# A change to a kernel

A Trainium2 kernel in Tile for eight cores. Each change is traced through the code before it is run; then its result is given, and at the end why.

## The inputs

From the reference program:

~~~python
D_MODEL = 1024
BATCH = 1
SEQ = 256
DEPTH = 2
MLSTM_HEADS = 4
MLSTM_QK_DIM = 128
MLSTM_V_DIM = 256
MLSTM_CHUNK = 64
CONV_K = 4
SB_HEADS = 16
SB_HEAD_DIM = D_MODEL // SB_HEADS
Q_BLOCK = 128
N_EXPERTS = 64
TOP_K = 8
N_GROUPS = 8
TOPK_GROUPS = 4
EXPERT_FF = 128
SHARED_FF = 256
ROUTED_SCALE = 2.5
EPS = 1e-6
MLSTM_QK = MLSTM_HEADS * MLSTM_QK_DIM
MLSTM_V = MLSTM_HEADS * MLSTM_V_DIM
SB_WIDTH = SB_HEADS * SB_HEAD_DIM
IN_WIDTH = 2 * MLSTM_QK + 2 * MLSTM_V + 2 * MLSTM_HEADS + 3 * SB_WIDTH + 2 * D_MODEL
kernel_name = 'hybrid_mlstm_stickbreak_moe'
_drawn_inputs = setup_float32
def setup_float32(seed: int = 0) -> dict:
    key = jax.random.key(0)
    ks = jax.random.split(key, 24)
    nrm = lambda k, shape, sc: jax.random.normal(k, shape, jnp.float32) * sc
    E, F, FS = N_EXPERTS, EXPERT_FF, SHARED_FF
    return {
        'x': nrm(ks[0], (BATCH, SEQ, D_MODEL), 1.0),
        'c': nrm(ks[1], (BATCH, D_MODEL), 1.0),
        'ada_w': nrm(ks[2], (DEPTH, D_MODEL, 6 * D_MODEL), 0.5 * D_MODEL ** -0.5),
        'ada_b': nrm(ks[3], (DEPTH, 6 * D_MODEL), 0.02),
        'norm1_w': 1.0 + nrm(ks[4], (DEPTH, D_MODEL), 0.05),
        'w_in': nrm(ks[5], (DEPTH, D_MODEL, IN_WIDTH), D_MODEL ** -0.5),
        'conv_w': nrm(ks[6], (DEPTH, CONV_K, 2 * MLSTM_QK), CONV_K ** -0.5),
        'conv_b': nrm(ks[7], (DEPTH, 2 * MLSTM_QK), 0.02),
        'm_igate_b': nrm(ks[8], (DEPTH, MLSTM_HEADS), 0.1),
        'm_fgate_b': 3.0 + nrm(ks[9], (DEPTH, MLSTM_HEADS), 0.5),
        'm_norm_w': 1.0 + nrm(ks[10], (DEPTH, MLSTM_V), 0.05),
        'w_proj_a': nrm(ks[11], (DEPTH, MLSTM_V, D_MODEL), MLSTM_V ** -0.5),
        'w_proj_b': nrm(ks[12], (DEPTH, SB_WIDTH, D_MODEL), SB_WIDTH ** -0.5),
        'w_out': nrm(ks[13], (DEPTH, D_MODEL, D_MODEL), D_MODEL ** -0.5),
        'norm2_w': 1.0 + nrm(ks[14], (DEPTH, D_MODEL), 0.05),
        'router_w': nrm(ks[15], (DEPTH, D_MODEL, E), D_MODEL ** -0.5),
        'router_b': nrm(ks[16], (DEPTH, E), 0.01),
        'w_gate': nrm(ks[17], (DEPTH, E, D_MODEL, F), D_MODEL ** -0.5),
        'w_up': nrm(ks[18], (DEPTH, E, D_MODEL, F), D_MODEL ** -0.5),
        'w_down': nrm(ks[19], (DEPTH, E, F, D_MODEL), F ** -0.5),
        'sh_gate': nrm(ks[20], (DEPTH, D_MODEL, FS), D_MODEL ** -0.5),
        'sh_up': nrm(ks[21], (DEPTH, D_MODEL, FS), D_MODEL ** -0.5),
        'sh_down': nrm(ks[22], (DEPTH, FS, D_MODEL), FS ** -0.5),
        'final_norm_w': 1.0 + nrm(ks[23], (D_MODEL,), 0.05),
    }
def setup_float32(seed=0):
    import zlib
    import numpy as np
    out = dict(_drawn_inputs(seed))
    spreads = {}
    factors = {'conv_b': 4.56, 'm_igate_b': 64.0}
    for name, (base, spread) in spreads.items():
        noise = np.random.default_rng([zlib.crc32(name.encode()), seed]).standard_normal(out[name].shape)
        drawn = base * np.exp(spread * noise) if base else spread * noise
        out[name] = __import__('jax').numpy.asarray(drawn.astype(out[name].dtype))
    for name, factor in factors.items():
        out[name] = (out[name] * factor).astype(out[name].dtype)
    return out
def setup_inputs():
    return {k: jnp.asarray(v).astype(jnp.bfloat16) for k, v in setup_float32(0).items()}
~~~

## The kernel

This version passes the check below. Parts that the changes do not touch are left out, as marked.

~~~python
from concourse import mybir
import concourse.bass as bass
F32 = mybir.dt.float32
BF = mybir.dt.bfloat16
AF = mybir.ActivationFunctionType
ALU = mybir.AluOpType
W8 = ("core_a", "core_b", "hbm")
G = [list(range(8))]
EPS = 1e-6
NEG = -1e30
def input_shard_spec():
    return {
        "c": (None, W8),
        "ada_w": (None, W8, None),
        "w_proj_a": (None, None, W8),
        "w_proj_b": (None, None, W8),
        "w_out": (None, W8, None),
        "m_norm_w": (None, W8),
        "w_gate": (None, W8, None, None),
        "w_up": (None, W8, None, None),
        "w_down": (None, W8, None, None),
        "sh_gate": (None, None, W8),
# ... lines 23 to 25 left out
def kernel(tc, ins, outs):
    nc = tc.nc
    V, A, T, P = nc.vector, nc.scalar, nc.tensor, nc.gpsimd
    out = outs[0].ap()
    E = mybir.EngineType
    LNEXP = "natural_log_exp_and_others"
    SILU = "silu_and_others"
    pid = nc.partition_id()
    hd = pid // 2
    half = pid % 2
    def gate(load, on):
        tc.add_manual_dep(
            load.ins, on.ins.name,
            mybir.DependencyInfo(mybir.DependencyClass.Sync, mybir.DependencyReason.DATA),
            reason="bulk load window",
        )
# ... lines 42 to 46 left out
    ):
        wpool = tc.sbuf_pool(name="wts", bufs=1)
        wp = wpool.__enter__()
        def ps(shape, dt=F32, tag="ps"):
            return pp.tile(shape, dt, name="ps", tag=tag)
        def wk(name, shape, dt=F32, bufs=1, tag=None):
            return sp.tile(shape, dt, name=name, tag=tag or name, bufs=bufs)
        ada = [{}, {}]
        def load_ada(l, h):
            ada[l][h] = wp.tile([128, 2048], BF, name=f"ada{l}_{h}", tag=f"ada_{l * h}_{h}")
            return nc.sync.dma_start(out=ada[l][h][:], in_=ins["ada_w"][l, :, h * 2048 : (h + 1) * 2048])
        BLK = dict(q=0, k=512, v=1024, o=2048, sq=3080, sk=4104, sv=5128, ga=6152, gb=7176)
        win = [{}, {}]
        def load_win(l, nm):
            w = ins["w_in"]
            if nm == "if":
                t = wp.tile([128, 8, 8], BF, name="w_if", tag="w_if")
                src = w[l, :, 3072:3080]
            elif nm == "v":
                t = wp.tile([128, 8, 256], BF, name="w_v", tag="w_v")
                src = w[l, :, bass.ds(hd * 256 + BLK[nm], 256)]
            else:
                t = wp.tile([128, 8, 128], BF, name=f"w_{nm}", tag=f"w_{nm}")
                base = hd if nm in ("q", "k") else pid
                src = w[l, :, bass.ds(base * 128 + BLK[nm], 128)]
            win[l][nm] = t
            return nc.sync.dma_start(out=t[:], in_=src.rearrange("(p k) c -> p k c", k=8))
        proj = [{}, {}]
        def load_proj(l, nm):
            if nm == "w_out":
                t = wp.tile([128, 1024], BF, name="w_out", tag=f"w_out{l}")
                r = nc.sync.dma_start(out=t[:], in_=ins["w_out"][l])
            else:
                t = wp.tile([128, 8, 128], BF, name=nm, tag=f"{nm}{l}")
                r = nc.sync.dma_start(out=t[:], in_=ins[nm][l].rearrange("(r p) c -> p r c", p=128))
            proj[l][nm] = t
            return r
        moe = [{}, {}]
        def load_exp(l, e):
            g = wp.tile([128, 8, 128], BF, name="wg", tag="wg", bufs=9)
            u = wp.tile([128, 8, 128], BF, name="wu", tag="wu", bufs=9)
            d = wp.tile([128, 1024], BF, name="wd", tag="wd", bufs=9)
            r = nc.sync.dma_start(out=g[:], in_=ins["w_gate"][l, e].rearrange("(p k) c -> p k c", k=8))
            nc.sync.dma_start(out=u[:], in_=ins["w_up"][l, e].rearrange("(p k) c -> p k c", k=8))
            nc.sync.dma_start(out=d[:], in_=ins["w_down"][l, e])
            moe[l][e] = (g, u, d)
            return r
        shd_t = cp.tile([128, 2, 1024], BF, name="shd_t")
        shw = [None, None]
        def load_shared(l):
            t = wp.tile([128, 8, 64], BF, name="shgu", tag=f"shgu{l}")
            r = nc.sync.dma_start(out=t[:, :, 0:32], in_=ins["sh_gate"][l].rearrange("(p k) c -> p k c", k=8))
            nc.sync.dma_start(out=t[:, :, 32:64], in_=ins["sh_up"][l].rearrange("(p k) c -> p k c", k=8))
            nc.sync.dma_start(out=shd_t[0:32, l, :], in_=ins["sh_down"][l])
            shw[l] = t
            return r
        A.preload_act_table_set(LNEXP)
        c_sb = cp.tile([128, 1], BF, name="c_sb")
        load_ada(0, 0)
        nc.scalar.dma_start(out=c_sb[:], in_=ins["c"][:, :].rearrange("o p -> p o"))
        x_nat = wp.tile([128, 2, 1024], BF, name="x_nat", tag="ada_1_1")
        nc.sync.dma_start(out=x_nat[:], in_=ins["x"][0].rearrange("(i t) d -> t i d", t=128))
        nw = cp.tile([128, 5, 8], BF, name="nw")
        nc.sync.dma_start(out=nw[:, 0:2, :], in_=ins["norm1_w"][:, :].rearrange("l (p r) -> p l r", r=8))
        adab = cp.tile([128, 12, 8], BF, name="adab")
# ... lines 112 to 115 left out
        x_own = cp.tile([32, 1024], BF, name="x_own")
        fz = cp.tile([128, 512], BF, name="fz")
        V.memset(fz[:], 0.5)
        def fill(n):
            if n:
                pf = ps([128, 512])
                for _ in range(n):
                    T.matmul(pf[:], lhsT=fz[:, 0:128], rhs=fz[:], start=True, stop=True)
        epst = cp.tile([128, 1], F32, name="epst")
        V.memset(epst[:], EPS)
        identf = cp.tile([128, 128], F32, name="identf")
# ... lines 127 to 131 left out
        ident = cp.tile([128, 128], BF, name="ident")
        V.tensor_copy(ident[:], identf[:])
        rows = cp.tile([32, 128], BF, name="rows")
        V.memset(rows[:], 0.0)
        mdiag = cp.tile([128, 256], F32, name="mdiag")
        V.memset(mdiag[:], 0.0)
        ntri = cp.tile([128, 128], F32, name="ntri")
        V.memset(ntri[:], -1.0)
        sel = cp.tile([8, 8, 128], BF, name="sel")
        V.memset(sel[:].rearrange("p a b -> p (a b)"), 1.0)
        triu = cp.tile([128, 128], F32, name="triu")
# ... lines 143 to 147 left out
        mneg = cp.tile([128, 128], BF, name="mneg")
# ... lines 149 to 165 left out
        skz = [cp.tile([128, 256], BF, name=f"skz{i}") for i in range(2)]
        svz = [cp.tile([128, 2, 128], BF, name=f"svz{i}") for i in range(2)]
# ... lines 168 to 170 left out
        shid = cp.tile([128, 256], BF, name="shid")
        P.memset(shid[:], 0.0)
        qk_pad = cp.tile([128, 2, 260], BF, name="qk_pad")
        P.memset(qk_pad[:].rearrange("p a b -> p (a b)"), 0.0)
        cf = cp.tile([128, 4], F32, name="cf")
# ... lines 176 to 179 left out
        chl = cp.tile([128, 2], BF, name="chl")
        V.tensor_copy(chl[:, 0:1], cf[:, 2:3])
        V.tensor_tensor(chl[:, 1:2], cf[:, 2:3], chl[:, 0:1], op=ALU.subtract)
        oinv = cp.tile([128, 128], BF, name="oinv")
        nones = cp.tile([128, 128], F32, name="nones")
        ones = cp.tile([128, 128], F32, name="ones")
        onesb = cp.tile([128, 1], BF, name="onesb")
        zrow = cp.tile([128, 256], F32, name="zrow")
        V.memset(oinv[:], 1.0 / 1024.0)
        V.memset(nones[:], -1.0)
        V.memset(ones[:], 1.0)
        V.memset(onesb[:], 1.0)
        V.memset(zrow[:], 0.0)
        V.memset(shd_t[:].rearrange("p a b -> p (a b)"), 0.0)
        def mod_mm(pst, idx, l, j, b):
            a = ada[l][j // 2]
            v = a[:, (j % 2) * 1024 : (j % 2) * 1024 + 1024].rearrange("k (p r) -> k r p", r=8)
            T.matmul(pst[:, idx, :], lhsT=v[:, b, :], rhs=chl[:], start=True, stop=True)
        fill(9)
        pm0 = ps([128, 16, 2])
        for j in (0, 1):
            for b in range(8):
                mod_mm(pm0, j * 8 + b, 0, j, b)
        m0 = cp.tile([128, 16], F32, name="m0")
        g_m0 = V.tensor_reduce(m0[:], pm0[:], axis=mybir.AxisListType.X, op=ALU.add)
        m0all = cp.tile([128, 8, 16], F32, name="m0all")
        with tc.collective(replica_groups=G, shared_outs=[m0all[:]], sems=1) as cc:
            (rs,) = cc.sems
            inc = cc.remote_dma_broadcast_einops(m0all[:], m0[:], remote_sem=rs, repeat="R p f -> S p R f")
            cc.wait_inc(rs, inc, acquire=[m0all[:]])
        gate(load_win(0, "sk"), g_m0)
        load_win(0, "if")
        cw, cb = ins["conv_w"], ins["conv_b"]
        for qk in range(2):
            off = qk * 512 + hd * 128
            nc.sync.dma_start(
                out=rows[qk * 10 : qk * 10 + 8, :],
                in_=cw[:, :, bass.ds(off, 128)].rearrange("l j c -> (l j) c"),
            )
            nc.sync.dma_start(out=rows[qk * 10 + 8 : qk * 10 + 10, :], in_=cb[:, bass.ds(off, 128)])
        nc.sync.dma_start(out=rows[20:22, :], in_=ins["m_norm_w"][:, :])
        ifb = cp.tile([128, 2, 8], BF, name="ifb")
        nc.sync.dma_start(
            out=ifb[:, 0, :], in_=ins["m_fgate_b"][:, :].rearrange("l h -> (l h)").partition_broadcast(128)
        )
        nc.sync.dma_start(
            out=ifb[:, 1, :], in_=ins["m_igate_b"][:, :].rearrange("l h -> (l h)").partition_broadcast(128)
        )
        for nm in ("q", "k", "v", "sv", "o", "ga", "gb"):
            load_win(0, nm)
        nc.sync.dma_start(out=x_own[:], in_=ins["x"][0, bass.ds(pid * 32, 32), :])
        load_ada(0, 1)
        load_ada(0, 2)
        nc.sync.dma_start(out=nw[:, 2:4, :], in_=ins["norm2_w"][:, :].rearrange("l (p r) -> p l r", r=8))
        nc.sync.dma_start(out=nw[:, 4, :], in_=ins["final_norm_w"].ap().rearrange("(p r) -> p r", r=8))
        rb = cp.tile([32, 2, 64], BF, name="rb")
        nc.sync.dma_start(
            out=rb[:].rearrange("p l e -> p (l e)"),
            in_=ins["router_b"][:, :].rearrange("l e -> (l e)").partition_broadcast(32),
        )
        rw = cp.tile([128, 2, 512], BF, name="rw")
        for l in range(2):
            nc.sync.dma_start(out=rw[:, l, :], in_=ins["router_w"][l].rearrange("(p s) e -> p (s e)", s=8))
        for nm in ("w_proj_b", "w_proj_a", "w_out"):
            load_proj(0, nm)
        load_shared(0)
        load_ada(1, 0)
        load_ada(1, 1)
        load_ada(1, 2)
        h1T = wk("h1T", [128, 256, 8], BF)
        ssq = cp.tile([128, 2], F32, name="ssq")
        rs0 = cp.tile([128, 2], F32, name="rs0")
        dg = cp.tile([128, 2, 2, 128], BF, name="dg")
        dgf = cp.tile([128, 2, 128], F32, name="dgf")
        for i in range(2):
            junk = wk("junk", [128, 1024], BF)
            A.activation(junk[:], x_nat[:, i, :], AF.Square, accum_out=ssq[:, i : i + 1])
        A.activation(rs0[:], ssq[:], AF.Ln, scale=1.0 / 1024, bias=epst[:])
        A.activation(rs0[:], rs0[:], AF.Exp, scale=-0.5)
        for i in range(2):
            V.tensor_scalar(dgf[:, i, :], identf[:], rs0[:, i : i + 1], None, op0=ALU.mult)
            V.tensor_copy(dg[:, i, 0, :], dgf[:, i, :])
            V.tensor_tensor(dg[:, i, 1, :], dgf[:, i, :], dg[:, i, 0, :], op=ALU.subtract)
        pxbs = []
        for bb in range(4):
            pxb = ps([128, 2, 256])
            for b2 in range(2):
                b = bb * 2 + b2
                for i in range(2):
                    xv = x_nat[:, i, :].rearrange("t (p r) -> t r p", r=8)[:, b, :]
                    o = pxb[:, b2, i * 128 : (i + 1) * 128]
                    T.matmul(o, lhsT=xv, rhs=dg[:, i, 0, :], start=True, stop=False)
                    T.matmul(o, lhsT=xv, rhs=dg[:, i, 1, :], start=False, stop=True)
            pxbs.append(pxb)
        nwf = cp.tile([128, 5, 8], F32, name="nwf")
        V.tensor_copy(nwf[:, 0:2], nw[:, 0:2])
        mod0 = cp.tile([128, 2, 8], F32, name="mod0")
# ... lines 277 to 281 left out
        ws0 = cp.tile([128, 8], F32, name="ws0")
# ... lines 283 to 293 left out
        cols = cp.tile([128, 32], F32, name="cols")
        ncb = cp.tile([128, 32], F32, name="ncb")
        cdiag = cp.tile([128, 2, 2, 4, 128], BF, name="cdiag")
        ifbo = cp.tile([128, 2, 2], F32, name="ifbo")
        rwf = cp.tile([128, 2, 8, 64], F32, name="rwf")
        rbf = cp.tile([32, 2, 64], F32, name="rbf")
        def build_cdiag(l):
            for qk in range(2):
                for j in range(4):
                    ci = qk * 10 + l * 4 + j
                    V.tensor_scalar(cdiag[:, l, qk, j, :], ident[:], cols[:, ci : ci + 1], None, op0=ALU.mult)
        def early_params():
            V.tensor_copy(
                ifbo[:],
                ifb[:].rearrange("p f (l h) -> p f l h", l=2)[:, :, :, bass.ds(hd, 1)].rearrange(
                    "p f l h -> p f (l h)"
                ),
            )
        def conv_params():
            pcol = ps([128, 32], BF)
            T.transpose(pcol[:], rows[:], ident[0:32, 0:32])
            V.tensor_copy(cols[:], pcol[:])
            V.tensor_scalar(ncb[:], cols[:], -1.0, None, op0=ALU.mult)
            build_cdiag(0)
        def late_params():
            V.tensor_copy(nwf[:, 2:5], nw[:, 2:5])
            V.tensor_copy(rwf[:].rearrange("p l s e -> p (l s e)"), rw[:].rearrange("p l f -> p (l f)"))
            V.tensor_copy(rbf[:], rb[:])
        early_params()
        conv_params()
        modo = cp.tile([128, 12, 8], F32, name="modo")
        def mods_mm(pm1, ljs, lo, hi):
            for i, (l, j) in enumerate(ljs):
                for b in range(8):
                    if lo <= i * 8 + b < hi:
                        mod_mm(pm1, i * 8 + b, l, j, b)
        def mods_send(pm1, n, tagn):
            m1 = cp.tile([128, 8 * n], F32, name="m1" + tagn)
            V.tensor_reduce(m1[:], pm1[:], axis=mybir.AxisListType.X, op=ALU.add)
            m1all = wk("m1all", [128, 8, 48])[:, :, 0 : 8 * n]
            allgather(m1[:], m1all)
            return m1all
        ljs_a = [(0, j) for j in range(2, 6)]
        ljs_b = [(1, j) for j in range(6)]
        def rest_mods_fin(ljs, m1all):
            n = len(ljs)
            o = ljs[0][0] * 6 + ljs[0][1]
            dst = modo[:, o : o + n, :]
            V.tensor_reduce(
                dst.rearrange("p j b -> p (j b)"), m1all.rearrange("p r f -> p f r"),
                axis=mybir.AxisListType.X, op=ALU.add,
            )
            V.tensor_tensor(dst, dst, adab[:, o : o + n, :], op=ALU.add)
        ws = cp.tile([128, 4, 8], F32, name="ws")
        def make_ws(i, lj, nwi):
            V.scalar_tensor_tensor(
                ws[:, i, :], modo[:, lj, :], 1.0, nwf[:, nwi, :], op0=ALU.add, op1=ALU.mult
            )
        def exchange(src, dst, **kw):
            with tc.collective(replica_groups=G, shared_outs=[dst], sems=1) as cc:
                (rs,) = cc.sems
                inc = cc.remote_dma_broadcast_einops(dst, src, remote_sem=rs, **kw)
                cc.wait_inc(rs, inc, acquire=[dst])
        def allgather(src, dst, pat="R p f -> S p R f"):
            exchange(src, dst, repeat=pat)
        def alltoall(src, dst, pat="R p (S c) -> S p R c"):
            exchange(src, dst, rearrange=pat)
        S3 = [128, 32, 8]
        def tb(v):
            return v.unsqueeze(1).to_broadcast(S3)
        def square(xt):
            sq = wk("sqx", S3, BF)
            A.activation(sq[:], xt[:], AF.Square)
            return sq
        def norm_mod(pr, wv, sh):
            sq = square(pr)
            xw = wk("xw", S3)
            V.tensor_tensor(xw[:], pr[:], tb(wv), op=ALU.mult)
            fill(4)
            p2 = ps([128, 32])
            for s in range(8):
                T.matmul(p2[:], lhsT=oinv[:], rhs=sq[:, :, s], start=s == 0, stop=s == 7)
            rstd = wk("rstd", [128, 32])
            A.activation(rstd[:], p2[:], AF.Ln, bias=epst[:])
            A.activation(rstd[:], rstd[:], AF.Exp, scale=-0.5)
            xn = wk("xT", S3, bufs=2)
            A.copy(xn[:], pr[:])
            V.tensor_tensor(xw[:], xw[:], rstd[:].unsqueeze(2).to_broadcast(S3), op=ALU.mult)
            ho = wk("ho", S3, BF)
            g = V.tensor_tensor(ho[:], xw[:], tb(sh), op=ALU.add)
            return xw, ho, g, xn
        def evac(part, acc, i, gv):
            if i % 2:
                return V.tensor_tensor(
                    part[:, :, 2 * i : 2 * i + 2].rearrange("p t s -> p s t"), acc[i][:],
                    gv[:, 2 * i : 2 * i + 2].unsqueeze(2).to_broadcast([128, 2, 256]), op=ALU.mult,
                )
            for s in (2 * i, 2 * i + 1):
                g = A.activation(part[:, :, s], acc[i][:, s % 2, :], AF.Copy, scale=gv[:, s : s + 1])
            return g
        def reduce_into_x(xt, part, wait_work):
            rcv = wk("rcv", [128, 8, 256], BF)
            alltoall(part[:].rearrange("p t s -> p (t s)"), rcv[:])
            pr = ps(S3)
            prf = pr[:].rearrange("p t s -> p (t s)")
            T.matmul(prf, lhsT=identf[:], rhs=xt[:].rearrange("p t s -> p (t s)"), start=True, stop=False)
            wait_work()
            for r in range(8):
                T.matmul(prf, lhsT=ident[:], rhs=rcv[:, r, :], start=False, stop=r == 7)
            return pr
        def sig_ln_exp(e):
            V.tensor_scalar(e, e, 1e18, None, op0=ALU.min)
            A.activation(e, e, AF.Ln, bias=1.0)
            A.activation(e, e, AF.Exp, scale=-1.0)
        for l in range(2):
            w = win[l]
            def projT(dst, wt):
                for k in range(8):
                    r = T.matmul(dst, lhsT=wt[:, k, :], rhs=h1T[:, :, k], start=k == 0, stop=k == 7)
                return r
            def projN(dst, wt, tt):
                for k in range(8):
                    r = T.matmul(
                        dst, lhsT=h1T[:, tt * 128 : (tt + 1) * 128, k], rhs=wt[:, k, :], start=k == 0, stop=k == 7
                    )
                return r
            psq = ps([128, 256])
            projT(psq[:], w["sq"])
            sqT = wk("sqT", [128, 256], BF)
            A.mul(sqT[:], psq[:], 0.125)
            psk = ps([128, 256])
            projT(psk[:], w["sk"])
            wif2 = wk("wif2", [128, 8, 2], BF)
            for f in range(2):
                V.tensor_copy(wif2[:, :, f : f + 1], w["if"][:, :, bass.ds(hd + (4 if f == 0 else 0), 1)])
            V.tensor_copy(skz[0][0:64, :], psk[0:64, :])
            V.tensor_copy(skz[1][64:128, :], psk[64:128, :])
            pq = ps([128, 256])
            projT(pq[:], w["q"])
            V.tensor_copy(qk_pad[:, 0, 4:260], pq[:])
            pk = ps([128, 256])
            projT(pk[:], w["k"])
            A.copy(qk_pad[:, 1, 4:260], pk[:])
            ptiny = ps([128, 16])
            pfi = ptiny[:, 0:4].rearrange("p (a b) -> p a b", a=2)
            for tt in range(2):
                projN(pfi[:, tt, :], wif2, tt)
            fb = ifbo[:, 0, l : l + 1]
            ib = ifbo[:, 1, l : l + 1]
            fa = wk("fa", [128, 2])
            fm = wk("fm", [128, 2])
            A.activation(fa[:], pfi[:, :, 0], AF.Abs, bias=fb)
            A.activation(fa[:], fa[:], AF.Exp, scale=-1.0)
            A.activation(fa[:], fa[:], AF.Ln, bias=1.0)
            V.tensor_scalar(fm[:], pfi[:, :, 0], fb, 0.0, op0=ALU.add, op1=ALU.min)
            V.tensor_tensor(fm[:], fm[:], fa[:], op=ALU.subtract)
            zs = []
            for h in range(2):
                z = ps([128, 384])
                T.matmul(z[:, 0:256], lhsT=skz[h][:, 0:128], rhs=sqT[:], start=True, stop=False, skip_group_check=True)
                T.matmul(
                    z[:, 256:384], lhsT=skz[h][:, 128:256], rhs=sqT[:, 128:256], start=False, stop=False,
                    skip_group_check=True,
                )
                T.matmul(z[:, 0:128], lhsT=ident[:], rhs=mneg[:], start=False, stop=False, skip_group_check=True)
                T.matmul(z[:, 256:384], lhsT=ident[:], rhs=mneg[:], start=False, stop=True, skip_group_check=True)
                zs.append(z)
            spxs = []
            def softplus(h):
                ab = wk("ab", [128, 384], bufs=2)
                A.activation(ab[:], zs[h][:], AF.Abs)
                A.activation(ab[:], ab[:], AF.Exp, scale=-1.0)
                A.activation(ab[:], ab[:], AF.Ln, bias=1.0)
                spx = wk("spx", [128, 384], bufs=2)
                V.scalar_tensor_tensor(spx[:], zs[h][:], 0.0, ab[:], op0=ALU.max, op1=ALU.add)
                spxs.append(spx)
# ... lines 470 to 509 left out
            for qk in range(2):
                bi = qk * 10 + 8 + l
                A.activation(sg[:, qk, :], sg[:, qk, :], AF.Ln, bias=1.0)
                A.activation(sg[:, qk, :], sg[:, qk, :], AF.Exp, scale=-1.0)
                V.scalar_tensor_tensor(
                    qkT[:, qk, :], pcv[:, qk, :], cols[:, bi : bi + 1], sg[:, qk, :], op0=ALU.add, op1=ALU.mult
                )
            Dm = wk("Dm", [128, 384])
            A.activation(Dm[:, 0:256], nR[:, 0:256], AF.Exp, bias=ucl[:, 0:1])
            A.activation(Dm[:, 256:384], nR[:, 256:384], AF.Exp, bias=ucl[:, 1:2])
            psv = ps([128, 2, 128])
            for tt in range(2):
                projN(psv[:, tt, :], w["sv"], tt)
            V.tensor_copy(svz[0][:, :, 0:64], psv[:, :, 0:64])
            V.tensor_copy(svz[1][:, :, 64:128], psv[:, :, 64:128])
            atts = []
            for h in range(2):
                z, spx = zs[h], spxs[h]
                T.matmul(z[:, 0:256], lhsT=ntri[:], rhs=spx[:, 0:256], start=False, stop=False, skip_group_check=True)
                T.matmul(
                    z[:, 128:256], lhsT=nones[:], rhs=spx[:, 256:384], start=False, stop=False, skip_group_check=True
                )
                T.matmul(z[:, 256:384], lhsT=ntri[:], rhs=spx[:, 256:384], start=False, stop=True, skip_group_check=True)
                at = wk("at", [128, 384], BF, bufs=2)
                A.activation(at[:], z[:], AF.Exp)
                atts.append(at)
            psc = ps([128, 384])
            T.matmul(psc[:, 0:256], lhsT=qkT[:, 1, 0:128], rhs=qkT[:, 0, :], start=True, stop=True)
            T.matmul(psc[:, 256:384], lhsT=qkT[:, 1, 128:256], rhs=qkT[:, 0, 128:256], start=True, stop=True)
            Wm = wk("Wm", [128, 384], BF)
            V.scalar_tensor_tensor(Wm[:], psc[:], 128.0**-0.5, Dm[:], op0=ALU.mult, op1=ALU.mult)
            pR = ptiny[:, 6:8]
            for i in range(2):
                T.matmul(
                    pR[:, i : i + 1], lhsT=Rt[0:1, i * 128 : (i + 1) * 128], rhs=ones[0:1, 0:1], start=True, stop=True
                )
            eM = wk("eM", [128, 2])
            V.tensor_tensor(eM[:], pR, Bs[:], op=ALU.add)
            pso = ps([128, 2, 128])
            for tt in range(2):
                projN(pso[:, tt, :], w["o"], tt)
            sgo = wk("sgo", [128, 2, 128])
            A.activation(eM[:], eM[:], AF.Exp, scale=-1.0)
            A.activation(sgo[:], pso[:], AF.Exp, scale=-1.0)
            phs = ps([128, 256])
            for h in range(2):
                T.matmul(
                    phs[:], lhsT=svz[h][:, 0, :], rhs=atts[h][:, 0:256], start=h == 0, stop=False, skip_group_check=True
                )
                T.matmul(
                    phs[:, 128:256], lhsT=svz[h][:, 1, :], rhs=atts[h][:, 256:384], start=False, stop=h == 1,
                    skip_group_check=True,
                )
            hsT = wk("hsT", [128, 256], BF)
            A.copy(hsT[:], phs[:])
            hsA = wk("hsA", [128, 8, 256], BF)
            allgather(hsT[:], hsA[:])
            sig_ln_exp(sgo[:])
            pn = [ps([128, 256]) for _ in range(2)]
            pden = ptiny[:, 8:10]
            T.matmul(pden[:, 0:1], lhsT=Wm[:, 0:128], rhs=onesb[:], start=True, stop=True)
            T.matmul(pden[:, 1:2], lhsT=Wm[:, 128:256], rhs=onesb[:], start=True, stop=False)
            T.matmul(pden[:, 1:2], lhsT=Wm[:, 256:384], rhs=onesb[:], start=False, stop=True)
            T.matmul(pn[0][:], lhsT=Wm[:, 0:128], rhs=vt[:, 0, :], start=True, stop=True)
            T.matmul(pn[1][:], lhsT=Wm[:, 128:256], rhs=vt[:, 0, :], start=True, stop=False)
            T.matmul(pn[1][:], lhsT=Wm[:, 256:384], rhs=vt[:, 1, :], start=False, stop=True)
            ad = wk("ad", [128, 4])
            ss = wk("ss", [128, 2])
            A.activation(ad[:, 0:2], pden, AF.Abs)
            for tt in range(2):
                jk = wk("jk", [128, 256], BF, bufs=2)
                A.activation(jk[:], pn[tt][:], AF.Square, accum_out=ss[:, tt : tt + 1])
            V.tensor_tensor(ad[:, 0:2], ad[:, 0:2], eM[:], op=ALU.max)
            V.reciprocal(ad[:, 0:2], ad[:, 0:2])
            V.tensor_tensor(ad[:, 2:4], ad[:, 0:2], ad[:, 0:2], op=ALU.mult)
            V.tensor_tensor(ss[:], ss[:], ad[:, 2:4], op=ALU.mult)
            A.activation(ss[:], ss[:], AF.Ln, scale=1.0 / 256, bias=epst[:])
            A.activation(ss[:], ss[:], AF.Exp, scale=-0.5)
            hmw = wk("hmw", [128, 2, 128])
            for tt in range(2):
                V.tensor_tensor(hmw[:, tt, :], pn[tt][:, 0:128], sgo[:, tt, :], op=ALU.mult)
            V.tensor_tensor(ss[:], ss[:], ad[:, 0:2], op=ALU.mult)
            hmN = [wk(f"hmN{tt}", [128, 128], BF) for tt in range(2)]
            A.activation(hmN[0][:], hmw[:, 0, :], AF.Copy, scale=ss[:, 0:1])
            V.tensor_scalar(hmN[1][:], hmw[:, 1, :], ss[:, 1:2], None, op0=ALU.mult)
            pg = ps([128, 2, 256])
            projT(pg[:, 0, :], w["ga"])
            projT(pg[:, 1, :], w["gb"])
            phT = ps([128, 256], BF)
            for tt in (1, 0):
                T.transpose(phT[:, tt * 128 : (tt + 1) * 128], hmN[tt][:], ident[:])
            hmT = wk("hmT", [128, 256], BF)
            g_hm = V.tensor_scalar(hmT[:], phT[:], cols[:, 20 + l : 21 + l], None, op0=ALU.mult)
            hmA = wk("hmA", [128, 8, 256], BF)
            allgather(hmT[:], hmA[:])
            sgab = wk("sgab", [128, 2, 256])
            A.activation(sgab[:], pg[:], AF.Exp, scale=-1.0)
            sig_ln_exp(sgab[:])
            if l == 0:
                gate(load_exp(0, 0), g_hm)
                load_exp(0, 1)
                late_params()
                pm_a = ps([128, 32, 2])
                mods_mm(pm_a, ljs_a, 0, 32)
                m_a = mods_send(pm_a, 4, "a")
                xT = wk("xT", S3, bufs=2)
                px = ps(S3)
                for s in range(8):
# ... lines 618 to 627 left out
            for r in range(8):
                T.matmul(pa[:], lhsT=proj[l]["w_proj_a"][:, r, :], rhs=hmA[:, r, :], start=r == 0, stop=r == 7)
            ya = wk("ya", [128, 256])
            V.tensor_tensor(ya[:], pa[:], sgab[:, 0, :], op=ALU.mult)
            yT = wk("yT", [128, 256], BF)
            V.tensor_tensor(yT[:], ya[:], yb[:], op=ALU.add)
            acc = [ps([128, 2, 256]) for _ in range(4)]
            wo = proj[l]["w_out"][:].rearrange("k (p r) -> k r p", r=8)
            part = wk("part", [128, 256, 8], BF, tag="hsA")
            if l == 0:
                rest_mods_fin(ljs_a, m_a)
                make_ws(0, 4, 2)
            for s in range(8):
                T.matmul(acc[s // 2][:, s % 2, :], lhsT=wo[:, s, :], rhs=yT[:], start=True, stop=True)
                if s % 2:
                    g_ev = evac(part, acc, s // 2, modo[:, l * 6 + 2, :])
            gate(load_exp(l, 2 + l), g_ev)
            if l == 0:
                build_cdiag(1)
                A.copy(xT[:], px[:])
                pm_b = ps([128, 48, 2])
                def wait_work():
                    mods_mm(pm_b, ljs_b, 0, 24)
                    fill(5)
            else:
                def wait_work():
                    fill(9)
            pr = reduce_into_x(xT, part, wait_work)
            hf, ho, g_ho, xT = norm_mod(pr, ws[:, 2 * l, :], modo[:, l * 6 + 3, :])
            A.preload_act_table_set(SILU)
            h2T = wk("h2T", [128, 256, 8], BF)
            allgather(ho[:].rearrange("p t s -> p (t s)"), h2T[:].rearrange("p (r t) s -> p r (t s)", r=8))
            V.tensor_tensor(hf[:], hf[:], tb(modo[:, l * 6 + 3, :]), op=ALU.add)
            gate(load_exp(l, 3 + l), g_ho)
            if l == 0:
                mods_mm(pm_b, ljs_b, 24, 48)
            else:
                fill(6)
            plt = ps([32, 64])
            for s in range(8):
                T.matmul(plt[:], lhsT=hf[:, :, s], rhs=rwf[:, l, s, :], start=s == 0, stop=s == 7)
            hus = {}
            def gu(e):
                g_w, u_w, _ = moe[l][e]
                pgu = ps([128, 2, 256])
                for i, ww in enumerate((g_w, u_w)):
                    for k in range(8):
                        T.matmul(pgu[:, i, :], lhsT=ww[:, k, :], rhs=h2T[:, :, k], start=k == 0, stop=k == 7)
                sl_ = wk("silu", [128, 256], BF, bufs=3)
                A.activation(sl_[:], pgu[:, 0, :], AF.Silu)
                hu = wk("hu", [128, 256], BF, bufs=8)
                V.tensor_tensor(hu[:], sl_[:], pgu[:, 1, :], op=ALU.mult)
                hus[e] = hu
            def gush():
                psh = ps([64, 256])
                for k in range(8):
                    T.matmul(psh[:], lhsT=shw[l][:, k, :], rhs=h2T[:, :, k], start=k == 0, stop=k == 7)
                ssg = wk("ssg", [32, 256], BF)
                A.activation(ssg[:], psh[0:32, :], AF.Silu)
                V.tensor_tensor(shid[0:32, :], ssg[:], psh[32:64, :], op=ALU.mult)
# ... lines 688 to 736 left out
            gtT = wk("gtT", [64, 32], BF)
            g_gt = V.tensor_copy(gtT[:], pgt[:])
            gown = wk("gown", [8, 8, 32], BF)
            alltoall(gtT[:], gown[:], "R (S e) t -> S e R t")
            if l == 0:
                m_b = mods_send(pm_b, 6, "b")
            if l == 0:
                gate(load_exp(0, 4), g_gt)
                for e in (5, 6, 7):
                    load_exp(0, e)
                for nm in ("sq", "sk", "if", "q", "k", "v"):
                    load_win(1, nm)
            else:
                gate(load_exp(1, 5), g_gt)
                load_exp(1, 6)
                load_exp(1, 7)
            gush()
            gu(2)
            def down(hid, dview, acc, first):
                for s in range(8):
                    r = T.matmul(
                        acc[s // 2][:, s % 2, :], lhsT=dview[:, s, :], rhs=hid[:],
                        start=first and s % 2 == 0, stop=False, skip_group_check=True,
                    )
                return r
            def dexp(e):
                return down(hids[e], moe[l][e][2][:].rearrange("k (p r) -> k r p", r=8), acc, False)
# ... lines 764 to 781 left out
            if l == 0:
                rest_mods_fin(ljs_b, m_b)
                make_ws(1, 7, 1)
                make_ws(2, 10, 3)
            part = wk("part", [128, 256, 8], BF, tag="hsA")
            d7 = moe[l][7][2][:].rearrange("k (p r) -> k r p", r=8)
            dexp(6)
            for s in range(8):
                T.matmul(
                    acc[s // 2][:, s % 2, :], lhsT=d7[:, s, :], rhs=hids[7][:],
                    start=False, stop=s % 2 == 1, skip_group_check=True,
                )
                if s % 2:
                    g_ev = evac(part, acc, s // 2, modo[:, l * 6 + 5, :])
            if l == 0:
                gate(load_win(1, "sv"), g_ev)
            pr = reduce_into_x(xT, part, lambda: fill(9))
            if l == 0:
                _, ho, g_ho, xT = norm_mod(pr, ws[:, 1, :], modo[:, 6, :])
                h1T = wk("h1T", [128, 256, 8], BF)
                allgather(ho[:].rearrange("p t s -> p (t s)"), h1T[:].rearrange("p (r t) s -> p r (t s)", r=8))
                fill(14)
                gate(load_win(1, "o"), g_ho)
                for nm in ("ga", "gb"):
                    load_win(1, nm)
                for nm in ("w_proj_a", "w_proj_b", "w_out"):
                    load_proj(1, nm)
                load_shared(1)
                for e in range(3):
                    load_exp(1, e)
        wpool.__exit__(None, None, None)
        with tc.sbuf_pool(name="fin", bufs=1) as fp:
# ... lines 814 to 822 left out
            y32 = fp.tile([32, 128, 8], BF, name="y32")
# ... lines 824 to 828 left out
            yA = fp.tile([32, 8, 1024], BF, name="yA")
# ... lines 830 to 836 left out
~~~

## The check

Each version is built for the chip and then run in the instruction-level simulator with its race detector on. The run must end, and the outputs must be finite and agree with the reference within bounds. A version can fail by a data race, a semaphore race, a deadlock, NaN or inf, wrong values, a read of memory that it has not written, or a refusal by the build. The simulator fills memory that was never written with NaN and refuses most reads of bytes that still belong to an earlier tile. Tile gives a tile its slot at its first write; tiles of one tag take their slots in the order in which the code first writes them, while other ready work may be reordered; a deadlock over slots is found when the kernel is built.

## Change 1, to the kernel above

~~~diff
--- before.py
+++ after.py
@@ -59,6 +59,11 @@
         win = [{}, {}]
         def load_win(l, nm):
             w = ins["w_in"]
+            if nm == "sv":
+                t = wp.tile([128, 8, 130], BF, name="w_sv", tag="w_sv")
+                win[l][nm] = t
+                src = w[l, :, bass.ds(pid * 128 + BLK[nm], 128)]
+                return nc.sync.dma_start(out=t[:, :, 0:128], in_=src.rearrange("(p k) c -> p k c", k=8))
             if nm == "if":
                 t = wp.tile([128, 8, 8], BF, name="w_if", tag="w_if")
                 src = w[l, :, 3072:3080]
@@ -190,7 +195,6 @@
         V.memset(ones[:], 1.0)
         V.memset(onesb[:], 1.0)
         V.memset(zrow[:], 0.0)
-        V.memset(shd_t[:].rearrange("p a b -> p (a b)"), 0.0)
         def mod_mm(pst, idx, l, j, b):
             a = ada[l][j // 2]
             v = a[:, (j % 2) * 1024 : (j % 2) * 1024 + 1024].rearrange("k (p r) -> k r p", r=8)
@@ -202,6 +206,8 @@
                 mod_mm(pm0, j * 8 + b, 0, j, b)
         m0 = cp.tile([128, 16], F32, name="m0")
         g_m0 = V.tensor_reduce(m0[:], pm0[:], axis=mybir.AxisListType.X, op=ALU.add)
+        fill(6)
+        V.memset(shd_t[:].rearrange("p a b -> p (a b)"), 0.0)
         m0all = cp.tile([128, 8, 16], F32, name="m0all")
         with tc.collective(replica_groups=G, shared_outs=[m0all[:]], sems=1) as cc:
             (rs,) = cc.sems
@@ -225,7 +231,7 @@
         nc.sync.dma_start(
             out=ifb[:, 1, :], in_=ins["m_igate_b"][:, :].rearrange("l h -> (l h)").partition_broadcast(128)
         )
-        for nm in ("q", "k", "v", "sv", "o", "ga", "gb"):
+        for nm in ("sv", "q", "k", "v", "o", "ga", "gb"):
             load_win(0, nm)
         nc.sync.dma_start(out=x_own[:], in_=ins["x"][0, bass.ds(pid * 32, 32), :])
         load_ada(0, 1)
@@ -240,25 +246,25 @@
         rw = cp.tile([128, 2, 512], BF, name="rw")
         for l in range(2):
             nc.sync.dma_start(out=rw[:, l, :], in_=ins["router_w"][l].rearrange("(p s) e -> p (s e)", s=8))
-        for nm in ("w_proj_b", "w_proj_a", "w_out"):
-            load_proj(0, nm)
-        load_shared(0)
-        load_ada(1, 0)
-        load_ada(1, 1)
-        load_ada(1, 2)
+        load_proj(0, "w_proj_b")
         h1T = wk("h1T", [128, 256, 8], BF)
         ssq = cp.tile([128, 2], F32, name="ssq")
         rs0 = cp.tile([128, 2], F32, name="rs0")
         dg = cp.tile([128, 2, 2, 128], BF, name="dg")
         dgf = cp.tile([128, 2, 128], F32, name="dgf")
-        for i in range(2):
-            junk = wk("junk", [128, 1024], BF)
-            A.activation(junk[:], x_nat[:, i, :], AF.Square, accum_out=ssq[:, i : i + 1])
+        junk = wk("junk", [128, 1024], BF)
+        junkf = wk("junkf", [128, 1024], tag="rcv")
+        A.activation(junk[:], x_nat[:, 0, :], AF.Square, accum_out=ssq[:, 0:1])
+        V.scalar_tensor_tensor(
+            junkf[:], x_nat[:, 1, :], 1.0, x_nat[:, 1, :], op0=ALU.mult, op1=ALU.mult, accum_out=ssq[:, 1:2]
+        )
         A.activation(rs0[:], ssq[:], AF.Ln, scale=1.0 / 1024, bias=epst[:])
         A.activation(rs0[:], rs0[:], AF.Exp, scale=-0.5)
         for i in range(2):
             V.tensor_scalar(dgf[:, i, :], identf[:], rs0[:, i : i + 1], None, op0=ALU.mult)
+        for i in range(2):
             V.tensor_copy(dg[:, i, 0, :], dgf[:, i, :])
+        for i in range(2):
             V.tensor_tensor(dg[:, i, 1, :], dgf[:, i, :], dg[:, i, 0, :], op=ALU.subtract)
         pxbs = []
         for bb in range(4):
@@ -334,7 +340,8 @@
             allgather(m1[:], m1all)
             return m1all
         ljs_a = [(0, j) for j in range(2, 6)]
-        ljs_b = [(1, j) for j in range(6)]
+        ljs_b = [(1, j) for j in range(4)]
+        ljs_c = [(1, j) for j in range(4, 6)]
         def rest_mods_fin(ljs, m1all):
             n = len(ljs)
             o = ljs[0][0] * 6 + ljs[0][1]
@@ -369,7 +376,7 @@
             sq = square(pr)
             xw = wk("xw", S3)
             V.tensor_tensor(xw[:], pr[:], tb(wv), op=ALU.mult)
-            fill(4)
+            fill(2)
             p2 = ps([128, 32])
             for s in range(8):
                 T.matmul(p2[:], lhsT=oinv[:], rhs=sq[:, :, s], start=s == 0, stop=s == 7)
@@ -417,27 +424,21 @@
                         dst, lhsT=h1T[:, tt * 128 : (tt + 1) * 128, k], rhs=wt[:, k, :], start=k == 0, stop=k == 7
                     )
                 return r
+            for f in range(2):
+                V.tensor_copy(w["sv"][:, :, 128 + f : 129 + f], w["if"][:, :, bass.ds(hd + (4 if f == 0 else 0), 1)])
             psq = ps([128, 256])
             projT(psq[:], w["sq"])
             sqT = wk("sqT", [128, 256], BF)
             A.mul(sqT[:], psq[:], 0.125)
             psk = ps([128, 256])
             projT(psk[:], w["sk"])
-            wif2 = wk("wif2", [128, 8, 2], BF)
-            for f in range(2):
-                V.tensor_copy(wif2[:, :, f : f + 1], w["if"][:, :, bass.ds(hd + (4 if f == 0 else 0), 1)])
             V.tensor_copy(skz[0][0:64, :], psk[0:64, :])
             V.tensor_copy(skz[1][64:128, :], psk[64:128, :])
-            pq = ps([128, 256])
-            projT(pq[:], w["q"])
-            V.tensor_copy(qk_pad[:, 0, 4:260], pq[:])
-            pk = ps([128, 256])
-            projT(pk[:], w["k"])
-            A.copy(qk_pad[:, 1, 4:260], pk[:])
             ptiny = ps([128, 16])
-            pfi = ptiny[:, 0:4].rearrange("p (a b) -> p a b", a=2)
+            psv = ps([128, 2, 130])
             for tt in range(2):
-                projN(pfi[:, tt, :], wif2, tt)
+                projN(psv[:, tt, :], w["sv"], tt)
+            pfi = psv[:, :, 128:130]
             fb = ifbo[:, 0, l : l + 1]
             ib = ifbo[:, 1, l : l + 1]
             fa = wk("fa", [128, 2])
@@ -447,6 +448,14 @@
             A.activation(fa[:], fa[:], AF.Ln, bias=1.0)
             V.tensor_scalar(fm[:], pfi[:, :, 0], fb, 0.0, op0=ALU.add, op1=ALU.min)
             V.tensor_tensor(fm[:], fm[:], fa[:], op=ALU.subtract)
+            V.tensor_copy(svz[0][:, :, 0:64], psv[:, :, 0:64])
+            V.tensor_copy(svz[1][:, :, 64:128], psv[:, :, 64:128])
+            pq = ps([128, 256])
+            projT(pq[:], w["q"])
+            V.tensor_copy(qk_pad[:, 0, 4:260], pq[:])
+            pk = ps([128, 256])
+            projT(pk[:], w["k"])
+            A.copy(qk_pad[:, 1, 4:260], pk[:])
             zs = []
             for h in range(2):
                 z = ps([128, 384])
@@ -517,11 +526,6 @@
             Dm = wk("Dm", [128, 384])
             A.activation(Dm[:, 0:256], nR[:, 0:256], AF.Exp, bias=ucl[:, 0:1])
             A.activation(Dm[:, 256:384], nR[:, 256:384], AF.Exp, bias=ucl[:, 1:2])
-            psv = ps([128, 2, 128])
-            for tt in range(2):
-                projN(psv[:, tt, :], w["sv"], tt)
-            V.tensor_copy(svz[0][:, :, 0:64], psv[:, :, 0:64])
-            V.tensor_copy(svz[1][:, :, 64:128], psv[:, :, 64:128])
             atts = []
             for h in range(2):
                 z, spx = zs[h], spxs[h]
@@ -533,6 +537,13 @@
                 at = wk("at", [128, 384], BF, bufs=2)
                 A.activation(at[:], z[:], AF.Exp)
                 atts.append(at)
+                if h == 0:
+                    pso = ps([128, 2, 128])
+                    for tt in range(2):
+                        projN(pso[:, tt, :], w["o"], tt)
+                    sgo = wk("sgo", [128, 2, 128])
+                    A.activation(sgo[:], pso[:], AF.Exp, scale=-1.0)
+                    sig_ln_exp(sgo[:])
             psc = ps([128, 384])
             T.matmul(psc[:, 0:256], lhsT=qkT[:, 1, 0:128], rhs=qkT[:, 0, :], start=True, stop=True)
             T.matmul(psc[:, 256:384], lhsT=qkT[:, 1, 128:256], rhs=qkT[:, 0, 128:256], start=True, stop=True)
@@ -545,26 +556,9 @@
                 )
             eM = wk("eM", [128, 2])
             V.tensor_tensor(eM[:], pR, Bs[:], op=ALU.add)
-            pso = ps([128, 2, 128])
-            for tt in range(2):
-                projN(pso[:, tt, :], w["o"], tt)
-            sgo = wk("sgo", [128, 2, 128])
             A.activation(eM[:], eM[:], AF.Exp, scale=-1.0)
-            A.activation(sgo[:], pso[:], AF.Exp, scale=-1.0)
-            phs = ps([128, 256])
-            for h in range(2):
-                T.matmul(
-                    phs[:], lhsT=svz[h][:, 0, :], rhs=atts[h][:, 0:256], start=h == 0, stop=False, skip_group_check=True
-                )
-                T.matmul(
-                    phs[:, 128:256], lhsT=svz[h][:, 1, :], rhs=atts[h][:, 256:384], start=False, stop=h == 1,
-                    skip_group_check=True,
-                )
-            hsT = wk("hsT", [128, 256], BF)
-            A.copy(hsT[:], phs[:])
-            hsA = wk("hsA", [128, 8, 256], BF)
-            allgather(hsT[:], hsA[:])
-            sig_ln_exp(sgo[:])
+            pg = ps([128, 2, 256])
+            projT(pg[:, 0, :], w["ga"])
             pn = [ps([128, 256]) for _ in range(2)]
             pden = ptiny[:, 8:10]
             T.matmul(pden[:, 0:1], lhsT=Wm[:, 0:128], rhs=onesb[:], start=True, stop=True)
@@ -573,12 +567,28 @@
             T.matmul(pn[0][:], lhsT=Wm[:, 0:128], rhs=vt[:, 0, :], start=True, stop=True)
             T.matmul(pn[1][:], lhsT=Wm[:, 128:256], rhs=vt[:, 0, :], start=True, stop=False)
             T.matmul(pn[1][:], lhsT=Wm[:, 256:384], rhs=vt[:, 1, :], start=False, stop=True)
+            phs = ps([128, 256])
+            for h in range(2):
+                T.matmul(
+                    phs[:], lhsT=svz[h][:, 0, :], rhs=atts[h][:, 0:256], start=h == 0, stop=False, skip_group_check=True
+                )
+                T.matmul(
+                    phs[:, 128:256], lhsT=svz[h][:, 1, :], rhs=atts[h][:, 256:384], start=False, stop=h == 1,
+                    skip_group_check=True,
+                )
             ad = wk("ad", [128, 4])
             ss = wk("ss", [128, 2])
             A.activation(ad[:, 0:2], pden, AF.Abs)
             for tt in range(2):
                 jk = wk("jk", [128, 256], BF, bufs=2)
                 A.activation(jk[:], pn[tt][:], AF.Square, accum_out=ss[:, tt : tt + 1])
+            hsT = wk("hsT", [128, 256], BF)
+            g_hs = A.copy(hsT[:], phs[:])
+            hsA = wk("hsA", [128, 8, 256], BF)
+            allgather(hsT[:], hsA[:])
+            if l == 0:
+                gate(load_proj(0, "w_proj_a"), g_hs)
+                load_proj(0, "w_out")
             V.tensor_tensor(ad[:, 0:2], ad[:, 0:2], eM[:], op=ALU.max)
             V.reciprocal(ad[:, 0:2], ad[:, 0:2])
             V.tensor_tensor(ad[:, 2:4], ad[:, 0:2], ad[:, 0:2], op=ALU.mult)
@@ -592,8 +602,6 @@
             hmN = [wk(f"hmN{tt}", [128, 128], BF) for tt in range(2)]
             A.activation(hmN[0][:], hmw[:, 0, :], AF.Copy, scale=ss[:, 0:1])
             V.tensor_scalar(hmN[1][:], hmw[:, 1, :], ss[:, 1:2], None, op0=ALU.mult)
-            pg = ps([128, 2, 256])
-            projT(pg[:, 0, :], w["ga"])
             projT(pg[:, 1, :], w["gb"])
             phT = ps([128, 256], BF)
             for tt in (1, 0):
@@ -606,8 +614,9 @@
             A.activation(sgab[:], pg[:], AF.Exp, scale=-1.0)
             sig_ln_exp(sgab[:])
             if l == 0:
-                gate(load_exp(0, 0), g_hm)
-                load_exp(0, 1)
+                gate(load_ada(1, 0), g_hm)
+                load_ada(1, 1)
+                load_shared(0)
                 late_params()
                 pm_a = ps([128, 32, 2])
                 mods_mm(pm_a, ljs_a, 0, 32)
@@ -637,18 +646,25 @@
             if l == 0:
                 rest_mods_fin(ljs_a, m_a)
                 make_ws(0, 4, 2)
+            else:
+                rest_mods_fin(ljs_c, m_c)
+                make_ws(2, 10, 3)
             for s in range(8):
                 T.matmul(acc[s // 2][:, s % 2, :], lhsT=wo[:, s, :], rhs=yT[:], start=True, stop=True)
                 if s % 2:
                     g_ev = evac(part, acc, s // 2, modo[:, l * 6 + 2, :])
-            gate(load_exp(l, 2 + l), g_ev)
+            if l == 0:
+                gate(load_exp(0, 0), g_ev)
+                load_exp(0, 1)
+            else:
+                gate(load_exp(1, 3), g_ev)
             if l == 0:
                 build_cdiag(1)
                 A.copy(xT[:], px[:])
-                pm_b = ps([128, 48, 2])
+                pm_b = ps([128, 32, 2])
                 def wait_work():
-                    mods_mm(pm_b, ljs_b, 0, 24)
-                    fill(5)
+                    mods_mm(pm_b, ljs_b, 0, 32)
+                    fill(4)
             else:
                 def wait_work():
                     fill(9)
@@ -658,11 +674,11 @@
             h2T = wk("h2T", [128, 256, 8], BF)
             allgather(ho[:].rearrange("p t s -> p (t s)"), h2T[:].rearrange("p (r t) s -> p r (t s)", r=8))
             V.tensor_tensor(hf[:], hf[:], tb(modo[:, l * 6 + 3, :]), op=ALU.add)
-            gate(load_exp(l, 3 + l), g_ho)
-            if l == 0:
-                mods_mm(pm_b, ljs_b, 24, 48)
+            if l == 0:
+                gate(load_exp(0, 2), g_ho)
             else:
-                fill(6)
+                gate(load_exp(1, 4), g_ho)
+            fill(6)
             plt = ps([32, 64])
             for s in range(8):
                 T.matmul(plt[:], lhsT=hf[:, :, s], rhs=rwf[:, l, s, :], start=s == 0, stop=s == 7)
@@ -739,12 +755,13 @@
             gown = wk("gown", [8, 8, 32], BF)
             alltoall(gtT[:], gown[:], "R (S e) t -> S e R t")
             if l == 0:
-                m_b = mods_send(pm_b, 6, "b")
-            if l == 0:
-                gate(load_exp(0, 4), g_gt)
-                for e in (5, 6, 7):
+                m_b = mods_send(pm_b, 4, "b")
+            if l == 0:
+                gate(load_exp(0, 3), g_gt)
+                for e in (4, 5, 6, 7):
                     load_exp(0, e)
-                for nm in ("sq", "sk", "if", "q", "k", "v"):
+                load_ada(1, 2)
+                for nm in ("sq", "sk", "if", "sv", "q", "k"):
                     load_win(1, nm)
             else:
                 gate(load_exp(1, 5), g_gt)
@@ -782,7 +799,7 @@
             if l == 0:
                 rest_mods_fin(ljs_b, m_b)
                 make_ws(1, 7, 1)
-                make_ws(2, 10, 3)
+                pm_c = ps([128, 16, 2])
             part = wk("part", [128, 256, 8], BF, tag="hsA")
             d7 = moe[l][7][2][:].rearrange("k (p r) -> k r p", r=8)
             dexp(6)
@@ -794,13 +811,18 @@
                 if s % 2:
                     g_ev = evac(part, acc, s // 2, modo[:, l * 6 + 5, :])
             if l == 0:
-                gate(load_win(1, "sv"), g_ev)
-            pr = reduce_into_x(xT, part, lambda: fill(9))
+                gate(load_win(1, "v"), g_ev)
+            def wait_work():
+                if l == 0:
+                    mods_mm(pm_c, ljs_c, 0, 16)
+                fill(5 if l == 0 else 9)
+            pr = reduce_into_x(xT, part, wait_work)
             if l == 0:
                 _, ho, g_ho, xT = norm_mod(pr, ws[:, 1, :], modo[:, 6, :])
                 h1T = wk("h1T", [128, 256, 8], BF)
                 allgather(ho[:].rearrange("p t s -> p (t s)"), h1T[:].rearrange("p (r t) s -> p r (t s)", r=8))
-                fill(14)
+                m_c = mods_send(pm_c, 2, "c")
+                fill(13)
                 gate(load_win(1, "o"), g_ho)
                 for nm in ("ga", "gb"):
                     load_win(1, nm)
~~~

### Trace

1. The hunks, in order:
- `load_win`: `w_sv` grows to [128,8,130], and the DMA fills columns 0:128.
- The `shd_t` memset moves after `g_m0`, and `fill(6)` is added.
- Layer 0 loads `sv` first among its group.
- `w_proj_a`, `w_out`, `load_shared(0)` and `load_ada(1,*)` leave the prologue.
- The second square goes to the Vector engine through `junkf`, tag `rcv`; the `dg` loops are split.
- `ljs_b` becomes 4 entries and `ljs_c` 2. `fill(4)` becomes `fill(2)`.
- `wif2` goes; `psv` [128,2,130] also carries the gates and moves up, and q and k move after it.
- `pso`/`sgo` move into the `h == 0` pass, `pg` half 0 moves up, and `phs`/`hsA` move down.
- Loads are re-gated, `pm_b` is 32 wide, `pm_c` is new, and `m_c` is sent at the end of layer 0.

2. Who writes columns 128 and 129 of `w_sv`? `V.tensor_copy(w["sv"][:, :, 128 + f : 129 + f], w["if"][...])` stands at the top of each layer, before `projN(psv[:, tt, :], w["sv"], tt)`. For f=0 it takes column hd+4, for f=1 column hd, exactly as the `wif2` copy did. The DMA writes 0:128, so all 130 columns are written.

3. The `sv` source is `pid * 128 + BLK[nm]`; the old branch had `base = pid` for `sv`. The values are identical. The layer 1 tile reuses tag `w_sv`, whose layer 0 readers are the two `projN` calls, finished long before the `g_gt` gate. The V copy of layer 1 comes after both layer 1 DMAs in the code.

4. Does the DMA touch the V columns? Its runs are 256 B on a 260 B pitch. The DMA page says below 512 B the engine does read-modify-write, but the Trainium skill does not say that neighbouring SBUF bytes are lost. The named byte ranges are disjoint.

5. PSUM shape of `psv`: 2·130·4 = 1040 B, within one 2 KiB bank. tt=0 runs k=0..7 to its stop, then tt=1 starts with `start=True`. Per the PSUM page that clears bits, not data, and tt=0 no longer accumulates. `pfi = psv[:, :, 128:130]` gives [128,2,2], and `pfi[:, :, 0]` is [128,2], matching `fa`. Scalar and Vector reads of this one bank are ordered by Tile's bank tracking.

6. `ptiny[:, 0:4]` loses its writer. The printed readers are `pR` (6:8) and `pden` (8:10), each written by matmuls first; gate readers go through the name `pfi`. Lines 470 to 509 are left out and nothing printed reads 0:4.

7. `junkf`: 1024·4 = 4096 B; `rcv` is 8·256·2 = 4096 B, so the tag does not grow. Order of first writes is `junkf`, then the `rcv` tiles. A peer may not write `rcv` until it is released here: `exchange` names `dst` in `shared_outs`, which puts the remote write under Tile's collective handshake. `junkf` finishes before `rs0`, far earlier.

8. The operands of the new `V.scalar_tensor_tensor`: two reads of `x_nat[:, 1, :]` starting on partition 0, so one quadrant; fp32 output in SBUF; accumulator into `ssq[:, 1:2]`. Can the accumulator combine with anything but a sum? The Vector page names accumulator outputs but gives no rule for this instruction, so this stays a residual doubt. `ssq` columns 0 and 1 are separately written and both precede the `AF.Ln`.

9. Mod loads against use. `load_ada(1,0)` takes tag `ada_0_0`, whose readers were j=0,1 at the start. `load_ada(1,1)` takes `ada_1_1` after `x_nat`. `load_ada(1,2)` has `ada_2_2` alone. `ljs_b` j=0..3 needs halves 0 and 1, loaded in the `g_hm` block before `wait_work`; `ljs_c` j=4,5 needs half 2, loaded in the `g_gt` block. All dictionary entries exist at trace time.

10. Indices. `mods_mm(pm_b, ljs_b, 0, 32)`: i=0,b=0 gives 0; i=2,b=0 gives 16; i=3,b=7 gives 31. That fills `pm_b` [128,32,2]. `pm_c`: 0 to 15 of 16. `mods_send` reduces to 32 and 16 columns. `rest_mods_fin(ljs_b)` writes `modo` 6:10; `ljs_c` gives o=10, n=2, hence 10:12.

11. Is `modo` 10 or 11 read too early? Layer 0's end uses `ws[:, 1]` (from 7) and `modo[:, 6]`. Layer 1 attention uses 8, its norm uses 9 and `ws[:, 2]`. `make_ws(2, 10, 3)` now follows `rest_mods_fin(ljs_c, m_c)` in layer 1, before that norm; 11 is read only by the last evac. This holds.

12. `m1all` has one buffer. `m_b` is consumed before `m_c` is sent, and `m_c` is consumed in layer 1 with no later user. No slot cycle.

13. Banks late in layer 0: `pm_c` gets its slot at its first write, after `pr`'s first matmul. Live then: up to four `acc` (all evacuated before `part` can be sent), `pr`, `pm_c`, one fill, then `p2`. That is at most eight even if nothing were freed. Pool depth is in the left-out lines 42 to 46.

14. Banks mid-layer: `z` of head 1, `ptiny`, `pso`, `psc`, `pg`, `pn` ×2, `phs` make eight. `pso` is freed by the `sgo` exp and `psc` by `Wm`, neither needing a later bank. Does early `psv` close a cycle? Its printed readers are the gate ops and `svz` copies, and none of them waits on a later bank; the hidden part is not seen.

15. `phs`: the group starts over 0:256, then the overlapping adds stay consecutive, unchanged. `svz` is written before it. `sgo` is finished by `sig_ln_exp` before `hmw`. `hsA` precedes `part` in the tag, as before.

16. Weights: `w_proj_a` and `w_out` are loaded before `pa` and `wo`; `load_shared(0)` before `gush()`, and its DMA follows the moved `shd_t` memset. Experts: before the left-out 688 to 736, layer 0 has 0,1,2 and layer 1 has 0 to 4; `gu(2)` is printed afterwards, consistent with only 0 and 1 there. Expert 3 now loads before `gush()`. Load order over the nine slots is still 0 to 7, then layer 1.

17. Gates: `A.copy` supplies `g_hs`, and `load_proj`, `load_ada` return the DMA. Each gate points back to an earlier producer, so the sync queue cannot wait on itself. SBUF growth is 32 B for `w_sv` against the dropped `wif2`; small.

18. Weighing: no fault follows from the printed lines. The riskiest new access is the matmul reading `w_sv` columns 128:130, closed by the V copies at the head of the layer. The Vector accumulator form and unseen bank pressure remain. The forecast is a pass.

Verdict before the run: it passes the check (chance of passing: 80 in 100).

### Result

The version passed the check.

## Why change 1 passed

A near version read memory that it had not written, or went out of bounds:

~~~text
concourse.bass_interp.WorkerFailure: Worker process crashed during simulation: 1 (exit code 1), 2 (exit code 1), 3 (exit code 1), 4 (exit code 1), 5 (exit code 1), 6 (exit code 1), 7 (exit code 1), 8 (exit code 1)
Worker 1 raised RuntimeError: Attempt to read data for sbuf tensor shd_t_115 (id: 6) accessed memory that's partially uninitialized
(The other workers' errors are in this exception's `raised`, and on stderr.)
~~~

From that version to this one:

~~~diff
--- before.py
+++ after.py
@@ -208,4 +208,5 @@
         g_m0 = V.tensor_reduce(m0[:], pm0[:], axis=mybir.AxisListType.X, op=ALU.add)
         fill(6)
+        V.memset(shd_t[:].rearrange("p a b -> p (a b)"), 0.0)
         m0all = cp.tile([128, 8, 16], F32, name="m0all")
         with tc.collective(replica_groups=G, shared_outs=[m0all[:]], sems=1) as cc:
~~~

The place most easily broken is `shd_t`. It is `cp.tile([128, 2, 1024], BF, name="shd_t")`, but its only printed DMA, in `load_shared`, is `nc.sync.dma_start(out=shd_t[0:32, l, :], in_=ins["sh_down"][l])`. Partitions 32 to 127 get their bytes only from `V.memset(shd_t[:].rearrange("p a b -> p (a b)"), 0.0)`. The change deletes that line after `V.memset(zrow[:], 0.0)` and writes it again after `fill(6)`. It still precedes `load_shared(0)` in the code, so the zeros land first and the DMA then overwrites 0:32.

The near version differs by that one line. Its run stopped with "sbuf tensor shd_t_115 (id: 6) accessed memory that's partially uninitialized" in worker 1; all eight workers crashed, and the text of the other seven errors is not shown. "Partially" fits 32 written partitions of 128. The message does not name the reader. Likely it is a `down` matmul contracting over 128 partitions against `shid`, whose rows 32 to 127 hold zeros from `P.memset(shid[:], 0.0)`; the call is in left-out lines.

The deciding rule comes from the check and the message: memory never written may as a rule not be read by such a matmul, and neither makes an exception for a read whose other operand is zero. What a chip would compute from such leftover bytes was not run.

The trace in hindsight. The forecast was right. Step 16 closed the deciding point in half a line, "its DMA follows the moved `shd_t` memset", without saying that 96 of the 128 partitions depend on it; step 18 ranked the `w_sv` columns riskier. Step 13 is false: "one fill" and "at most eight even if nothing were freed". Between the first matmul of that `pr` and `p2`, layer 0 fills twice, `fill(5)` and `fill(2)`, so four `acc`, `pr`, `pm_c`, two fills and `p2` make nine; freed slots are what let it fit. Steps 6, 13, 14 and 16 met left-out lines. The pass settles, for the simulator, the accumulator doubt of step 8 and the bank doubt of step 14.

To carry over. When an initialising memset is moved, check which partitions only it writes, here those beyond a DMA that fills 0:32 of 128, and that it still precedes that DMA and every full-height read.
